# A change to a kernel

A Trainium2 kernel in Tile for eight cores. Each change is traced through the code before it is run; then its result is given, and at the end why.

## The inputs

From the reference program:

~~~python
D_MODEL = 1024
BATCH = 1
SEQ = 1024
DEPTH = 1
CHUNK = 64
EPS = 1e-6
DN_HEADS = 4
DN_DK = 128
DN_DV = 128
DN_QK_W = DN_HEADS * DN_DK
DN_V_W = DN_HEADS * DN_DV
DN_QKV_W = 2 * DN_QK_W + DN_V_W
CONV_WIDTH = 4
SWA_Q_HEADS = 8
SWA_KV_HEADS = 2
SWA_HEAD_DIM = 64
SWA_Q_W = SWA_Q_HEADS * SWA_HEAD_DIM
SWA_KV_W = SWA_KV_HEADS * SWA_HEAD_DIM
SWA_WINDOW = 128
SWA_WINDOW_CHUNKS = SWA_WINDOW // CHUNK
PEER_HEADS = 8
PEER_N_KEYS = 128
PEER_N_EXPERTS = PEER_N_KEYS * PEER_N_KEYS
PEER_D_KEY = 256
PEER_D_HALF = PEER_D_KEY // 2
PEER_TOPK = 16
PEER_TOKEN_BLOCK = 128
IN_SIZES = (DN_QKV_W, DN_HEADS, DN_HEADS, DN_V_W, SWA_Q_W, SWA_KV_W, SWA_KV_W, D_MODEL, D_MODEL)
IN_WIDTH = sum(IN_SIZES)
kernel_name = 'hybrid_deltanet_swa_peer_block'
_drawn_inputs = setup_float32
def setup_float32(seed: int = 0) -> dict:
    key = jax.random.key(0)
    ks = jax.random.split(key, 24)
    f32 = jnp.float32
    L = DEPTH
    D = D_MODEL
    def nrm(k, shape, scale):
        return jax.random.normal(k, shape, f32) * scale
    dt = jnp.exp(jax.random.uniform(ks[8], (L, DN_HEADS), f32, math.log(1e-3), math.log(1e-1)))
    return {
        'x': nrm(ks[0], (BATCH, SEQ, D), 1.0),
        'c': nrm(ks[1], (BATCH, D), 1.0),
        'ada_w': nrm(ks[2], (L, D, 6 * D), 0.5 * D ** -0.5),
        'ada_b': nrm(ks[3], (L, 6 * D), 0.02),
        'norm1_gain': 1.0 + nrm(ks[4], (L, D), 0.02),
        'w_in': nrm(ks[5], (L, D, IN_WIDTH), D ** -0.5),
        'conv_w': nrm(ks[6], (L, DN_QKV_W, CONV_WIDTH), CONV_WIDTH ** -0.5),
        'dn_a_log': jnp.log(jax.random.uniform(ks[7], (L, DN_HEADS), f32, 1.0, 16.0)),
        'dn_dt_bias': dt + jnp.log(-jnp.expm1(-dt)),
        'dn_out_gain': 1.0 + nrm(ks[9], (L, DN_DV), 0.02),
        'swa_sinks': nrm(ks[10], (L, SWA_Q_HEADS), 1.0),
        'w_dn_up': nrm(ks[11], (L, DN_V_W, D), DN_V_W ** -0.5),
        'w_swa_up': nrm(ks[12], (L, SWA_Q_W, D), SWA_Q_W ** -0.5),
        'w_out': nrm(ks[13], (L, D, D), D ** -0.5),
        'norm2_gain': 1.0 + nrm(ks[14], (L, D), 0.02),
        'peer_w_q': nrm(ks[15], (L, D, PEER_HEADS * PEER_D_KEY), D ** -0.5),
        'peer_sub_keys': nrm(ks[16], (L, PEER_HEADS, 2, PEER_N_KEYS, PEER_D_HALF), PEER_D_HALF ** -0.5),
        'peer_u': nrm(ks[17], (L, PEER_N_EXPERTS, D), D ** -0.5),
        'peer_v': nrm(ks[18], (L, PEER_N_EXPERTS, D), PEER_HEADS ** -0.5),
        'final_gain': 1.0 + nrm(ks[19], (D,), 0.02),
    }
def setup_float32(seed=0):
    import zlib
    import numpy as np
    out = dict(_drawn_inputs(seed))
    spreads = {}
    factors = {'ada_b': 3.793,
     'norm1_gain': 8.0,
     'dn_out_gain': 8.0,
     'swa_sinks': 8.0,
     'norm2_gain': 51.134,
     'final_gain': 7.845}
    for name, (base, spread) in spreads.items():
        noise = np.random.default_rng([zlib.crc32(name.encode()), seed]).standard_normal(out[name].shape)
        drawn = base * np.exp(spread * noise) if base else spread * noise
        out[name] = __import__('jax').numpy.asarray(drawn.astype(out[name].dtype))
    for name, factor in factors.items():
        out[name] = (out[name] * factor).astype(out[name].dtype)
    return out
def setup_inputs():
    return {k: jnp.asarray(v).astype(jnp.bfloat16) for k, v in setup_float32(0).items()}
~~~

## The kernel

This version passes the check below. Parts that the changes do not touch are left out, as marked.

~~~python
from contextlib import ExitStack
import ml_dtypes
import numpy as np
import concourse.bass as bass
from concourse import mybir
F32, BF, F16 = mybir.dt.float32, mybir.dt.bfloat16, mybir.dt.float16
I32, U32, U16 = mybir.dt.int32, mybir.dt.uint32, mybir.dt.uint16
ACT = mybir.ActivationFunctionType
ALU = mybir.AluOpType
AX = mybir.AxisListType.X
GROUPS = [list(range(8))]
ALL8 = ("core_a", "core_b", "hbm")
EPS = 1e-6
def input_shard_spec():
    return {
        "ada_w": (None, None, ALL8),
        "ada_b": (None, ALL8),
        "peer_u": (None, ALL8, None),
        "peer_v": (None, ALL8, None),
    }
def _consts():
    p = np.arange(128)[:, None]
# ... lines 23 to 39 left out
    flags[0, :, 1] = 1.0
    return cbf, cf16, cf32, flags
def kernel(tc, ins, outs):
    nc = tc.nc
    out = outs[0]
    pid = nc.partition_id()
    half = pid // 4
    head = pid % 4
    mm = nc.tensor.matmul
    act = nc.scalar.activation
    V = nc.vector
    G = nc.gpsimd
    with ExitStack() as top:
        cp = top.enter_context(tc.tile_pool(name="cp", bufs=1))
        psp = top.enter_context(tc.tile_pool(name="psp", bufs=8, space=bass.MemoryType.PSUM))
        def bank(shape, dt=F32):
            n = int(np.prod(shape[1:]))
            t = psp.tile([128, 2048 // mybir.dt.size(dt)], dt, tag="bank", name="bank")
            ap = t[:, 0:n]
            if len(shape) == 3:
                ap = ap.rearrange("p (a b) -> p a b", a=shape[1])
            return ap
        ncopy = [0]
        def evac(o, i):
            ncopy[0] += 1
            if ncopy[0] % 2:
                V.tensor_copy(o, i)
            else:
                nc.scalar.copy(o, i)
        a_cbf, a_cf16, a_cf32, a_fl = _consts()
        cbf = cp.tile([128, 640], BF, name="cbf")
        cf16 = cp.tile([128, 512], F16, name="cf16")
        cf32 = cp.tile([128, 384], F32, name="cf32")
        flg = cp.tile([128, 2], F32, name="flg")
        vec = cp.tile([32, 128], BF, name="vec")
        p1 = ExitStack()
        pa = p1.enter_context(tc.tile_pool(name="pa", bufs=1))
        pz = p1.enter_context(tc.tile_pool(name="pz", bufs=2))
        pw = p1.enter_context(tc.tile_pool(name="pw", bufs=4))
        pfx = ExitStack()
        pf = pfx.enter_context(tc.tile_pool(name="pf", bufs=1))
        pex = ExitStack()
        pe = pex.enter_context(tc.tile_pool(name="pe", bufs=1, side="right"))
        ada = pe.tile([128, 8, 768], BF, name="ada")
# ... lines 84 to 95 left out
        id16, maskd, masko, iota = (cf16[:, i * 128:(i + 1) * 128] for i in range(4))
        id32, triu, ones32 = (cf32[:, i * 128:(i + 1) * 128] for i in range(3))
        mhalf = cp.tile([128, 8], F32, name="mhalf")
        G.memset(mhalf[:], -0.5)
        xh = pe.tile([128, 5, 1024], BF, name="xh")
# ... lines 101 to 105 left out
        wqkv = pf.tile([128, 8, 384], BF, name="wqkv")
        for ct in range(3):
            nc.sync.dma_start(wqkv[:, :, ct * 128:(ct + 1) * 128], win[:, :, bass.ds(ct * 512 + head * 128, 128)])
        wab = pf.tile([128, 8, 8], BF, name="wab")
        nc.scalar.dma_start(wab[:], win[:, :, 1536:1544])
        cw = pa.tile([128, 3, 4], BF, name="cw")
        for ct in range(3):
            nc.scalar.dma_start(cw[:, ct, :], ins["conv_w"][0][bass.ds(ct * 512 + head * 128, 128), :])
        adt = pa.tile([128, 8], BF, name="adt")
        nc.scalar.dma_start(adt[:, 0:4], ins["dn_a_log"][0, :].partition_broadcast(128))
        nc.scalar.dma_start(adt[:, 4:8], ins["dn_dt_bias"][0, :].partition_broadcast(128))
        snk = pa.tile([128, 8], BF, name="snk")
        nc.scalar.dma_start(snk[:], ins["swa_sinks"][0, :].partition_broadcast(128))
        gdn128 = pa.tile([128, 128], BF, name="gdn128")
        nc.scalar.dma_start(gdn128[:], ins["dn_out_gain"][0, :].partition_broadcast(128))
        xown = cp.tile([128, 1024], BF, name="xown")
        nc.scalar.dma_start(xown[:], xin[bass.ds(pid * 128, 128), :])
        fgb = cp.tile([128, 1024], BF, name="fgb")
        nc.scalar.dma_start(fgb[:], ins["final_gain"][:].partition_broadcast(128))
        def wblock(c0, n):
            t = pw.tile([128, 4096], BF, tag="wblk", name="wblk")
            v = t[:, 0:8 * n].rearrange("p (a b) -> p a b", a=8)
            nc.sync.dma_start(v, win[:, :, c0:c0 + n])
            return v
        pvec = bank([128, 30], BF)
        nc.tensor.transpose(pvec, vec[0:30, :], id_bf[0:30, 0:30])
        vT = cp.tile([128, 30], F32, name="vT")
        V.tensor_copy(vT[:], pvec)
        sc = pa.tile([128, 8], F16, name="sc")
# ... lines 135 to 139 left out
        modo = cp.tile([128, 6], F32, name="modo")
        V.tensor_tensor(modo[:], pmod, vT[:, 24:30], ALU.add)
        modr = cp.tile([128, 8, 6], F32, name="modr")
        def allgather(dst, src, pat):
            with tc.collective(replica_groups=GROUPS, shared_outs=[dst], sems=1) as cc:
                (recv,) = cc.sems
                inc = cc.remote_dma_broadcast_einops(dst, src, remote_sem=recv, repeat=pat)
                cc.wait_inc(recv, inc, acquire=[dst])
        def alltoall(dst, src, pat):
            with tc.collective(replica_groups=GROUPS, shared_outs=[dst], sems=1) as cc:
                (recv,) = cc.sems
                inc = cc.remote_dma_broadcast_einops(dst, src, remote_sem=recv, rearrange=pat)
                cc.wait_inc(recv, inc, acquire=[dst])
        allgather(modr[:], modo[:], "R p f -> S p R f")
        mod = modr[:].rearrange("p a b -> p (a b)")
        gs1 = cp.tile([128, 8], F32, name="gs1")
        V.scalar_tensor_tensor(gs1[:], mod[:, 8:16], 1.0, vT[:, 8:16], ALU.add, ALU.mult)
        gs2 = cp.tile([128, 8], F32, name="gs2")
        V.scalar_tensor_tensor(gs2[:], mod[:, 32:40], 1.0, vT[:, 16:24], ALU.add, ALU.mult)
        hT = pf.tile([128, 8, 576], F16, name="hT")
        ptb = [bank([128, 2, 512], F16) for _ in range(4)]
        pth = bank([128, 8, 64], F16)
        ssq = pa.tile([128, 5], F32, name="ssq")
        rs = pa.tile([128, 5], F32, name="rs")
        for i in range(5):
            n = 64 if i == 0 else 128
            xi = xh[0:n, i, :]
            junk = pe.tile([128, 1024], BF, tag="junk", name="junk", bufs=2)
# ... lines 168 to 173 left out
            xn = pe.tile([128, 1024], F16, tag="xn", name="xn", bufs=2)
# ... lines 175 to 180 left out
        for k in range(8):
            if k % 2:
                act(hT[:, k, 64:576], ptb[k // 2][:, k % 2, :], ACT.Identity, bias=mod[:, k:k + 1], scale=gs1[:, k:k + 1])
                act(hT[:, k, 0:64], pth[:, k, :], ACT.Identity, bias=mod[:, k:k + 1], scale=gs1[:, k:k + 1])
            else:
                V.tensor_scalar(hT[:, k, 64:576], ptb[k // 2][:, k % 2, :], gs1[:, k:k + 1], mod[:, k:k + 1], ALU.mult, ALU.add)
                V.tensor_scalar(hT[:, k, 0:64], pth[:, k, :], gs1[:, k:k + 1], mod[:, k:k + 1], ALU.mult, ALU.add)
        hO = pa.tile([128, 8, 192], F16, name="hO")
        G.tensor_copy(hO[:], hT[:, :, bass.ds(head * 128, 192)])
        diag = pf.tile([128, 12, 128], BF, name="diag")
        for ct in range(3):
            for j in range(4):
                G.tensor_scalar(diag[:, ct * 4 + j, :], id_bf, cw[:, ct, j:j + 1], None, ALU.mult)
        pab = bank([128, 4, 8])
        for c in range(4):
            for k in range(8):
                mm(pab[:, c, :], hT[:, k, 64 + c * 128:192 + c * 128], wab[:, k, :], start=k == 0, stop=k == 7)
        abs_ = pa.tile([128, 4, 8], F32, name="abs_")
        V.tensor_copy(abs_[:], pab)
        av = pa.tile([128, 4], F32, name="av")
        bv = pa.tile([128, 4], F32, name="bv")
        hd = pa.tile([128, 2], F32, name="hd")
# ... lines 203 to 206 left out
        beta = pa.tile([128, 4], F32, name="beta")
        nbeta = pa.tile([128, 4], F32, name="nbeta")
# ... lines 209 to 213 left out
        for ct in range(3):
# ... lines 215 to 219 left out
            pre = pf.tile([128, 516], F16, name=f"pre{ct}")
            V.tensor_scalar(pre[:, 0:3], phalo[:, ct, 0:3], flg[:, 0:1], None, ALU.mult)
            evac(pre[:, 3:515], pp)
            pc = bank([128, 512])
            for j in range(4):
                mm(pc, diag[:, ct * 4 + j, :], pre[:, j:j + 512], start=j == 0, stop=j == 3)
            y = pf.tile([128, 512], F16, name=f"yT{ct}")
            act(y[:], pc, ACT.Silu)
            yT.append(y)
        sp1 = pa.tile([128, 4], F32, name="sp1")
        sp2 = pa.tile([128, 4], F32, name="sp2")
        ld = pa.tile([128, 4], F32, name="ld")
        V.tensor_scalar(av[:], av[:], hd[:, 1:2], None, ALU.add)
        V.scalar_tensor_tensor(sp1[:], av[:], -1.0, av[:], ALU.mult, ALU.min)
        act(sp1[:], sp1[:], ACT.Exp)
        act(sp2[:], sp1[:], ACT.Ln, bias=1.0)
        V.scalar_tensor_tensor(sp2[:], av[:], 0.0, sp2[:], ALU.max, ALU.add)
        ea = pa.tile([128, 1], F32, name="ea")
        act(ea[:], hd[:, 0:1], ACT.Exp)
        V.tensor_scalar(ld[:], sp2[:], ea[:, 0:1], -1.0, ALU.mult, ALU.mult)
        onesbf = cp.tile([128, 128], BF, name="onesbf")
        G.memset(onesbf[:], 1.0)
        epst = cp.tile([128, 2], F32, name="epst")
# ... lines 243 to 245 left out
        for ct in range(2):
            sq = pf.tile([128, 512], BF, name=f"sq{ct}")
# ... lines 248 to 250 left out
            lr = pf.tile([128, 512], F32, name=f"lr{ct}")
            act(lr[:], pq, ACT.Ln, bias=epst[:, 0:1])
            if ct == 0:
                act(lr[:], lr[:], ACT.Exp, scale=-0.5, bias=epst[:, 1:2])
            else:
                act(lr[:], lr[:], ACT.Exp, scale=-0.5)
            n = pa.tile([128, 512], F16, name=f"nT{ct}")
            V.tensor_tensor(n[:], yT[ct][:], lr[:], ALU.mult)
            nT.append(n)
        qT, kT = nT
        vTt = yT[2]
        pkn = bank([128, 4, 128], F16)
        pvn = bank([128, 4, 128], F16)
        for c in range(4):
            nc.tensor.transpose(pkn[:, c, :], kT[:, c * 128:(c + 1) * 128], id16)
            nc.tensor.transpose(pvn[:, c, :], vTt[:, c * 128:(c + 1) * 128], id16)
        kN = pa.tile([128, 4, 128], F16, name="kN")
        vN = pa.tile([128, 4, 128], F16, name="vN")
# ... lines 269 to 273 left out
        gg = pa.tile([128, 16], F32, name="gg")
        V.tensor_scalar(gg[:, 0:4], pg[:, 0:4], -1.0, None, ALU.mult)
        V.tensor_tensor(gg[:, 4:8], pg[:, 4:8], gg[:, 0:4], ALU.add)
        eg = pa.tile([128, 12], F32, name="eg")
# ... lines 278 to 286 left out
        eG = pa.tile([128, 512], F32, name="eG")
        act(eG[:], pgb.rearrange("p a b -> p (a b)"), ACT.Exp)
        gam = pa.tile([128, 4, 128], F32, name="gam")
        for c in range(4):
            act(gam[:, c, :], pgm[:, c, :], ACT.Exp, bias=gg[:, c:c + 1])
        qdT = pa.tile([128, 512], F16, name="qdT")
        V.tensor_tensor(qdT[:], qT[:], eG[:], ALU.mult)
        ke = pa.tile([128, 4, 128], F16, name="ke")
        kd = pa.tile([128, 4, 128], F16, name="kd")
# ... lines 296 to 304 left out
        tz = pa.tile([128, 4, 128], F16, name="tz")
        for c in range(4):
            V.scalar_tensor_tensor(tz[:, c, :], pgr[:, c, :], nbeta[:, c:c + 1], gam[:, c, :], ALU.mult, ALU.mult)
        aT = pa.tile([128, 4, 128], F16, name="aT")
        V.tensor_tensor(aT[:], pqk, gam[:], ALU.mult)
        def ztile(tag):
            return pz.tile([128, 4, 128], F16, tag=tag, name=tag, bufs=1 if tag in ("zo", "Pt", "Wt", "TT") else 2)
        def bc4(m):
            return m.unsqueeze(1).to_broadcast([128, 4, 128])
        z, zo = ztile("z"), ztile("zo")
        V.tensor_tensor(z[:], tz[:], bc4(maskd), ALU.mult)
        G.tensor_tensor(zo[:], tz[:], bc4(masko), ALU.mult)
        P = ztile("P")
        G.tensor_tensor(P[:], z[:], bc4(id16), ALU.add)
        def transp4(src, tag):
            pt = bank([128, 4, 128], F16)
            for c in range(4):
                nc.tensor.transpose(pt[:, c, :], src[:, c, :], id16)
            t = ztile(tag)
            evac(t[:], pt)
            return t
        def mul4(pairs, tag):
            pt = bank([128, 4, 128])
            for c in range(4):
                for i, (a, b) in enumerate(pairs):
                    mm(pt[:, c, :], a if a is id16 else a[:, c, :], b[:, c, :], start=i == 0, stop=i == len(pairs) - 1)
            t = ztile(tag)
            evac(t[:], pt)
            return t
        zt = transp4(z, "zt")
        for lvl in range(5):
# ... lines 336 to 339 left out
            P = mul4([(id16, P), (zt, P)], "P")
        Pt = transp4(P, "Pt")
        Wt = mul4([(zo, Pt)], "Wt")
        TT = mul4([(id16, P), (Wt, P)], "TT")
# ... lines 344 to 348 left out
        u2 = pa.tile([128, 4, 256], F32, name="u2")
# ... lines 350 to 352 left out
        wT = pa.tile([128, 4, 128], F16, name="wT")
        nc.scalar.copy(wT[:], pwt)
        st32 = pz.tile([128, 256], F32, tag="st32", name="st32")
        st16 = pz.tile([128, 256], F16, tag="st16", name="st16")
# ... lines 357 to 359 left out
        ol = pa.tile([128, 4, 128], F32, name="ol")
        rT = pa.tile([128, 4, 128], F16, name="rT")
        for c in range(4):
# ... lines 363 to 365 left out
            vn = pz.tile([128, 256], F16, tag="vn", name="vn")
# ... lines 367 to 374 left out
            n16 = pz.tile([128, 256], F16, tag="st16", name="st16")
            V.scalar_tensor_tensor(n16[:], st32[:], eg[:, 4 + c:5 + c], ps2, ALU.mult, ALU.add)
            if c < 3:
                n32 = pz.tile([128, 256], F32, tag="st32", name="st32")
                V.scalar_tensor_tensor(n32[:], st32[:], eg[:, 4 + c:5 + c], ps2, ALU.mult, ALU.add)
                st32 = n32
            st16 = n16
            nc.scalar.copy(ol[:, c, :], po[:, 0:128])
            nc.scalar.copy(rT[:, c, :], po[:, 128:256])
        sall = pa.tile([128, 8, 128], F16, name="sall")
        allgather(sall[:], st16[:, 0:128], "R p f -> S p R f")
        sin = pa.tile([128, 128], F16, name="sin")
        V.tensor_scalar(sin[:].unsqueeze(1), sall[:, bass.ds(head, 1), :], flg[:, 0:1], None, ALU.mult)
        osend = pa.tile([128, 8, 128], F16, name="osend")
        G.memset(osend[:], 0.0)
        pof = bank([128, 4, 128])
        for c in range(4):
            mm(pof[:, c, :], rT[:, c, :], sin[:], start=True, stop=True)
        V.tensor_tensor(osend[:, bass.ds(half * 4, 4), :], pof, ol[:], ALU.add)
        orcv = pa.tile([128, 8, 128], F16, name="orcv")
        alltoall(orcv[:], osend[:], "R p S f -> S p R f")
        pex.close()
        pfx.close()
        pr_ = top.enter_context(tc.tile_pool(name="pr_", bufs=1, side="right", reuse_waits="tile"))
        UT = pr_.tile([128, 16, 8, 128], BF, tag="UT", name="UT")
        pl = p1.enter_context(tc.tile_pool(name="pl", bufs=1, reuse_waits="tile"))
# ... lines 401 to 406 left out
        sqT = pl.tile([128, 4, 128], F16, name="sqT")
# ... lines 408 to 413 left out
        skT = pl.tile([128, 2, 2, 192], F16, name="skT")
# ... lines 415 to 422 left out
        sv = pl.tile([128, 2, 128], F16, name="sv")
# ... lines 424 to 426 left out
        smask = pl.tile([128, 192], BF, name="smask")
        V.scalar_tensor_tensor(smask[:], swh, flg[:, 1:2], swm, ALU.mult, ALU.add)
        nmx = pl.tile([128, 8], F32, name="nmx")
        den = pl.tile([128, 8], F32, name="den")
        snf = pl.tile([128, 8], F32, name="snf")
# ... lines 432 to 441 left out
        ngm = pl.tile([128, 8], F32, name="ngm")
        V.tensor_scalar(ngm[:], nmx[:], -1.0, None, ALU.mult)
        pr = pl.tile([128, 8, 192], F16, name="pr")
# ... lines 445 to 448 left out
        es = pl.tile([128, 8], F32, name="es")
# ... lines 450 to 453 left out
        prT = pl.tile([128, 8, 2, 128], F16, name="prT")
        G.memset(prT[64:128, :, 1, :], 0.0)
        for hb in range(2):
            pt0 = bank([128, 4, 128], F16)
            pt1 = bank([128, 4, 128], F16)
            for h in range(4):
                nc.tensor.transpose(pt0[:, h, :], pr[:, hb * 4 + h, 0:128], id16)
                nc.tensor.transpose(pt1[0:64, h, :], pr[:, hb * 4 + h, 128:192], id16)
            evac(prT[:, hb * 4:hb * 4 + 4, 0, :], pt0)
            evac(prT[0:64, hb * 4:hb * 4 + 4, 1, :], pt1[0:64])
        pos = bank([128, 8, 64])
        for h in range(8):
            kv = slice((h // 4) * 64, (h // 4 + 1) * 64)
            mm(pos[:, h, :], prT[:, h, 0, :], sv[:, 0, kv], start=True, stop=False)
            mm(pos[:, h, :], prT[:, h, 1, :], sv[:, 1, kv], start=False, stop=True)
        osw = pl.tile([128, 8, 64], F16, name="osw")
        V.tensor_tensor(osw[:], pos, den[:].unsqueeze(2).to_broadcast([128, 8, 64]), ALU.mult)
        oswT = pl.tile([128, 4, 128], F16, name="oswT")
        pt = bank([128, 4, 128], F16)
        oswf = osw[:].rearrange("p a b -> p (a b)")
        for i in range(4):
            nc.tensor.transpose(pt[:, i, :], oswf[:, i * 128:(i + 1) * 128], id16)
        evac(oswT[:], pt)
        def tok_proj(c0):
            w = wblock(c0, 512)
            p = bank([128, 512])
            for k in range(8):
                mm(p, hO[:, k, 64:192], w[:, k, :], start=k == 0, stop=k == 7)
            return p
        pzz = tok_proj(1544)
        zth = pl.tile([128, 512], F32, name="zth")
        gz = pl.tile([128, 4, 128], F32, name="gz")
# ... lines 486 to 489 left out
        sgd = pl.tile([128, 1024], F32, name="sgd")
        sgs = pl.tile([128, 1024], F32, name="sgs")
# ... lines 492 to 496 left out
        def wstream(src, shape):
            t = pw.tile([128, 4096], BF, tag="wblk", name="wst")
            v = t[:].rearrange("p (a b) -> p a b", a=shape[0])
            nc.sync.dma_start(v, src)
            return v
        wsu = wstream(ins["w_swa_up"][0].rearrange("(k p) c -> p k c", p=128), (4, 1024))
        for n in range(2):
# ... lines 504 to 507 left out
        g1b = pl.tile([128, 1024], F32, name="g1b")
        g2b = cp.tile([128, 1024], F32, name="g2b")
        for (dst, base) in ((g1b, 16), (g2b, 40)):
            for n in range(2):
                p = bank([128, 4, 128])
                for i in range(4):
                    mm(p[:, i, :], mod[:, base + n * 4 + i:base + n * 4 + i + 1].to_broadcast([128, 128]), id32, start=True, stop=True)
                evac(dst[:, n * 512:(n + 1) * 512], p.rearrange("p a b -> p (a b)"))
        sk = pl.tile([128, 16, 128], BF, name="sk")
        nc.sync.dma_start(sk[:], ins["peer_sub_keys"][0].rearrange("h p n d -> n (h p) d"))
        sbT = pl.tile([128, 16, 128], BF, name="sbT")
        for i in range(2):
# ... lines 520 to 535 left out
        osq = pl.tile([128, 4, 128], F32, name="osq")
        V.tensor_tensor(osq[:], oh, oh, ALU.mult)
        oss = pl.tile([128, 4], F32, name="oss")
# ... lines 539 to 542 left out
        og = pl.tile([128, 4, 128], F16, name="og")
        V.tensor_tensor(og[:], osq[:], oss[:].unsqueeze(2).to_broadcast([128, 4, 128]), ALU.mult)
        ogT = pl.tile([128, 4, 128], F16, name="ogT")
        pt = bank([128, 4, 128], F16)
# ... lines 547 to 549 left out
        mg = pl.tile([128, 1024], F16, name="mg")
        mgT = pl.tile([128, 8, 128], F16, name="mgT")
        for n in range(2):
# ... lines 553 to 556 left out
            V.tensor_tensor(sgd[:, s], p, sgd[:, s], ALU.mult)
            V.tensor_tensor(mg[:, s], sgd[:, s], sgs[:, s], ALU.add)
            pt = bank([128, 4, 128], F16)
            for i in range(4):
                nc.tensor.transpose(pt[:, i, :], mg[:, n * 512 + i * 128:n * 512 + (i + 1) * 128], id16)
            evac(mgT[:, n * 4:n * 4 + 4, :], pt)
        x1 = cp.tile([128, 1024], F32, name="x1")
        xss = cp.tile([128, 4], F32, name="xss")
        for n in range(2):
            s = slice(n * 512, (n + 1) * 512)
            p = bank([128, 512])
            for k in range(8):
                mm(p, mgT[:, k, :], wou[n][:, k, :], start=k == 0, stop=k == 7)
            V.tensor_tensor(x1[:, s], p, g1b[:, s], ALU.mult)
            V.tensor_tensor(x1[:, s], x1[:, s], xown[:, s], ALU.add)
            act(sgd[:, s], x1[:, s], ACT.Square, accum_out=xss[:, n:n + 1])
        V.tensor_tensor(xss[:, 2:3], xss[:, 0:1], xss[:, 1:2], ALU.add)
        V.tensor_scalar(xss[:, 2:3], xss[:, 2:3], 1.0 / 1024, EPS, ALU.mult, ALU.add)
        G.tensor_tensor(xss[:, 3:4], xss[:, 2:3], mhalf[:, 0:1], ALU.pow)
        h2n = pl.tile([128, 1024], F16, name="h2n")
        V.tensor_scalar(h2n[:], x1[:], xss[:, 3:4], None, ALU.mult)
        h2T = cp.tile([128, 8, 128], F16, name="h2T")
        for n in range(2):
            pt = bank([128, 4, 128], F16)
            for i in range(4):
                k = n * 4 + i
                nc.tensor.transpose(pt[:, i, :], h2n[:, k * 128:(k + 1) * 128], id16)
            for i in range(4):
                k = n * 4 + i
                if i % 2:
                    act(h2T[:, k, :], pt[:, i, :], ACT.Identity, bias=mod[:, 24 + k:25 + k], scale=gs2[:, k:k + 1])
                else:
                    V.tensor_scalar(h2T[:, k, :], pt[:, i, :], gs2[:, k:k + 1], mod[:, 24 + k:25 + k], ALU.mult, ALU.add)
        h2A = cp.tile([128, 8, 1024], F16, name="h2A")
        allgather(h2A[:], h2T[:].rearrange("p a b -> p (a b)"), "R p f -> S p R f")
        scs = cp.tile([128, 16, 128], F32, name="scs")
        wqv = ins["peer_w_q"][0].rearrange("(k p) c -> p k c", p=128)
        for b in range(4):
            wq = wstream(wqv[:, :, b * 512:(b + 1) * 512], (8, 512))
            p = bank([128, 4, 128])
            for i in range(4):
                for k in range(8):
                    mm(p[:, i, :], wq[:, k, i * 128:(i + 1) * 128], h2T[:, k, :], start=k == 0, stop=k == 7)
            qp = pl.tile([128, 4, 128], F16, tag="qp", name="qp", bufs=2)
            evac(qp[:], p)
            p2 = bank([128, 4, 128])
            for i in range(4):
                mm(p2[:, i, :], qp[:, i, :], sbT[:, b * 4 + i, :], start=True, stop=True)
            nc.scalar.copy(scs[:, b * 4:b * 4 + 4, :], p2)
        p1.close()
        p2x = top.enter_context(tc.tile_pool(name="p2x", bufs=1, reuse_waits="tile"))
        p2b = top.enter_context(tc.tile_pool(name="p2b", bufs=2, reuse_waits="tile"))
        vsrc = ins["peer_v"][0].rearrange("(m p) d -> p m d", p=128)
        Vw0 = p2x.tile([128, 16, 512], BF, name="Vw0")
        for i in range(2):
            nc.sync.dma_start(Vw0[:, 8 * i:8 * i + 8, :], vsrc[:, 8 * i:8 * i + 8, 0:512])
        svl = p2x.tile([128, 16, 16], F32, name="svl")
        six = p2x.tile([128, 16, 16], U32, name="six")
        for r in range(16):
            V.max(svl[:, r, 0:8], scs[:, r, :])
            tmp = p2b.tile([128, 128], F32, tag="tmp", name="tmp")
            V.match_replace(tmp[:], svl[:, r, 0:8], scs[:, r, :], -3.0e38)
            V.max(svl[:, r, 8:16], tmp[:])
            V.max_index(six[:, r, 0:8], svl[:, r, 0:8], scs[:, r, :])
            V.max_index(six[:, r, 8:16], svl[:, r, 8:16], scs[:, r, :])
        sif = p2x.tile([128, 16, 16], F32, name="sif")
        V.tensor_copy(sif[:], six[:])
        sv4 = svl[:].rearrange("p (h s) k -> p h s k", s=2)
        si4 = sif[:].rearrange("p (h s) k -> p h s k", s=2)
        i1s = p2x.tile([128, 8, 16], F32, name="i1s")
        V.tensor_scalar(i1s[:], si4[:, :, 0, :], 128.0, 512.0, ALU.mult, ALU.add)
        NC_ = 50
        cand = p2x.tile([128, 8, NC_], F32, name="cand")
        code = p2x.tile([128, 8, NC_], F32, name="code")
# ... lines 631 to 638 left out
        cv = p2x.tile([128, 8, 16], F32, name="cv")
        for h in range(8):
            V.max(cv[:, h, 0:8], cand[:, h, :])
            tmp2 = p2b.tile([128, NC_], F32, tag="tmp2", name="tmp2")
            V.match_replace(tmp2[:], cv[:, h, 0:8], cand[:, h, :], -3.0e38)
            V.max(cv[:, h, 8:16], tmp2[:])
        m_bc = cv[:, :, 0:1].to_broadcast([128, 8, NC_])
        t_bc = cv[:, :, 15:16].to_broadcast([128, 8, NC_])
        e16 = p2x.tile([128, 8, 16], F32, name="e16")
        V.tensor_tensor(e16[:], cv[:], cv[:, :, 0:1].to_broadcast([128, 8, 16]), ALU.subtract)
        act(e16[:], e16[:], ACT.Exp)
        zs = p2x.tile([128, 8], F32, name="zs")
        V.tensor_reduce(zs[:], e16[:], AX, ALU.add)
        V.reciprocal(zs[:], zs[:])
        ec = p2x.tile([128, 8, NC_], F32, name="ec")
        V.tensor_tensor(ec[:], cand[:], m_bc, ALU.subtract)
        act(ec[:], ec[:], ACT.Exp)
        w16 = p2x.tile([128, 8, NC_], F16, name="w16")
        V.tensor_tensor(w16[:], ec[:], zs[:].unsqueeze(2).to_broadcast([128, 8, NC_]), ALU.mult)
        msk = p2x.tile([128, 8, NC_], F32, name="msk")
        V.tensor_tensor(msk[:], cand[:], t_bc, ALU.is_ge)
        ci = p2x.tile([128, 8, NC_], I32, name="ci")
        wi = p2x.tile([128, 8, NC_], I32, name="wi")
        V.tensor_copy(ci[:], code[:])
        V.tensor_copy(wi[:], w16[:].bitcast(U16))
        V.tensor_scalar(ci[:], ci[:], 15, None, ALU.logical_shift_left)
        V.tensor_tensor(ci[:], ci[:], wi[:], ALU.bitwise_or)
        key = p2x.tile([128, 8, NC_], F32, name="key")
        V.tensor_tensor(key[:], ci[:].bitcast(F32), msk[:], ALU.mult)
        ks = p2x.tile([128, 8, 16], F32, name="ks")
        for h in range(8):
            V.max(ks[:, h, 0:8], key[:, h, :])
            tmp2 = p2b.tile([128, NC_], F32, tag="tmp2", name="tmp2")
# ... lines 672 to 674 left out
        ti = p2x.tile([128, 3, 128], I32, name="ti")
        V.tensor_scalar(ti[:, 0, :], ki, 22, 255, ALU.logical_shift_right, ALU.bitwise_and)
        V.tensor_scalar(ti[:, 1, :], ki, 15, 127, ALU.logical_shift_right, ALU.bitwise_and)
        V.tensor_scalar(ti[:, 2, :], ki, 32767, None, ALU.bitwise_and)
        tf = p2x.tile([128, 3, 128], F16, name="tf")
        V.tensor_scalar(tf[:, 0, :], ti[:, 0, :], -4.0, None, ALU.add)
        V.tensor_copy(tf[:, 1, :], ti[:, 1, :])
        V.tensor_copy(tf[:, 2, :].bitcast(U16), ti[:, 2, :])
        ptf = bank([128, 3, 128], F16)
        for i in range(3):
            nc.tensor.transpose(ptf[:, i, :], tf[:, i, :], id16)
        tT = p2x.tile([128, 3, 128], F32, name="tT")
        V.tensor_copy(tT[:], ptf)
        gr = [p2x.tile([128, 2, 8, 512], F16, tag=f"gr{i}", name=f"gr{i}") for i in range(2)]
        TB = 8
        for tb in range(128 // TB):
            o1 = p2b.tile([128, TB, 128], F16, tag="o1", name="o1")
            o2 = p2b.tile([128, TB, 128], F16, tag="o2", name="o2")
            for t in range(TB):
                tt = tb * TB + t
                V.tensor_scalar(o1[:, t, :], iota, tT[:, 0, tt:tt + 1], None, ALU.is_equal)
                V.tensor_scalar(o2[:, t, :], iota, tT[:, 1, tt:tt + 1], tT[:, 2, tt:tt + 1], ALU.is_equal, ALU.mult)
            if tb % 4 == 0:
                gsend = p2b.tile([128, 128, 32], F16, tag="gsend", name="gsend")
            for q in range(TB // 4):
                p = bank([128, 4, 128])
                for t in range(4):
                    mm(p[:, t, :], o2[:, q * 4 + t, :], o1[:, q * 4 + t, :], start=True, stop=True)
                t0 = (tb * TB + q * 4) % 32
                evac(gsend[:, :, t0:t0 + 4].rearrange("p i t -> p t i"), p)
            if tb % 4 == 3:
                qq = tb // 4
                alltoall(gr[qq // 2][:, qq % 2, :, :], gsend[:].rearrange("p i t -> p (i t)").rearrange("p (s f) -> p s f", s=8), "R p S f -> S p R f")
        actT = p2x.tile([128, 16, 1024], F16, name="actT")
        h2v = h2A[:].rearrange("p r (k t) -> p k r t", k=8)
        for m in range(16):
            for n in range(2):
                p = bank([128, 512])
                for k in range(8):
                    mm(p, UT[:, m, k, :], h2v[:, k, 4 * n:4 * n + 4, :], start=k == 0, stop=k == 7)
                act(actT[:, m, n * 512:(n + 1) * 512], p, ACT.Gelu)
        av4 = actT[:].rearrange("p m (r t) -> p m r t", r=8)
        for qq in range(4):
            gv = gr[qq // 2][:, qq % 2, :, :].rearrange("p r (m t) -> p m r t", m=16)
            for m in range(16):
                a = av4[:, m, :, qq * 32:(qq + 1) * 32]
                V.tensor_tensor(a, a, gv[:, m, :, :], ALU.mult)
        Vw1 = pr_.tile([128, 16, 512], BF, tag="UT", name="Vw1")
        for i in range(2):
            nc.sync.dma_start(Vw1[:, 8 * i:8 * i + 8, :], vsrc[:, 8 * i:8 * i + 8, 512:1024])
        prec = p2x.tile([128, 2, 8, 512], F16, tag="gr0", name="prec")
        x2 = p2x.tile([128, 1024], F32, name="x2")
        fss = p2x.tile([128, 4], F32, name="fss")
        for n in range(2):
            s = slice(n * 512, (n + 1) * 512)
            part = p2b.tile([128, 8, 512], F16, tag="gsend", name="part")
            for j in range(8):
                p = bank([128, 512])
                for m in range(16):
                    mm(p, actT[:, m, j * 128:(j + 1) * 128], (Vw1 if n else Vw0)[:, m, :], start=m == 0, stop=m == 15)
                evac(part[:, j, :], p)
            alltoall(prec[:, n, :, :], part[:], "R p S f -> S p R f")
            p = bank([128, 512])
            for j in range(8):
                mm(p, id16, prec[:, n, j, :], start=j == 0, stop=j == 7)
            V.tensor_tensor(x2[:, s], p, g2b[:, s], ALU.mult)
            V.tensor_tensor(x2[:, s], x2[:, s], x1[:, s], ALU.add)
            jk = p2b.tile([128, 512], F32, tag="o1", name="jk")
            act(jk[:], x2[:, s], ACT.Square, accum_out=fss[:, n:n + 1])
        V.tensor_tensor(fss[:, 2:3], fss[:, 0:1], fss[:, 1:2], ALU.add)
        V.tensor_scalar(fss[:, 2:3], fss[:, 2:3], 1.0 / 1024, EPS, ALU.mult, ALU.add)
        G.tensor_tensor(fss[:, 3:4], fss[:, 2:3], mhalf[:, 0:1], ALU.pow)
        yo = p2x.tile([128, 1024], BF, name="yo")
        V.scalar_tensor_tensor(yo[:], x2[:], fss[:, 3:4], fgb[:], ALU.mult, ALU.mult)
        yall = p2x.tile([128, 8, 1024], BF, tag="gr1", name="yall")
        allgather(yall[:], yo[:], "R p f -> S p R f")
        nc.sync.dma_start(out[0].rearrange("(r p) d -> p r d", p=128), yall[:])
~~~

## The check

Each version is built for the chip and then run in the instruction-level simulator with its race detector on. The run must end, and the outputs must be finite and agree with the reference within bounds. A version can fail by a data race, a semaphore race, a deadlock, NaN or inf, wrong values, a read of memory that it has not written, or a refusal by the build. The simulator fills memory that was never written with NaN and refuses most reads of bytes that still belong to an earlier tile. Tile gives a tile its slot at its first write; tiles of one tag take their slots in the order in which the code first writes them, while other ready work may be reordered; a deadlock over slots is found when the kernel is built.

## Change 1, to the kernel above

~~~diff
--- before.py
+++ after.py
@@ -506,8 +506,7 @@
                 mm(p, oswT[:, i, :], wsu[:, i, n * 512:(n + 1) * 512], start=i == 0, stop=i == 3)
             V.tensor_tensor(sgs[:, n * 512:(n + 1) * 512], p, sgs[:, n * 512:(n + 1) * 512], ALU.mult)
         g1b = pl.tile([128, 1024], F32, name="g1b")
-        g2b = cp.tile([128, 1024], F32, name="g2b")
-        for (dst, base) in ((g1b, 16), (g2b, 40)):
+        for (dst, base) in ((g1b, 16),):
             for n in range(2):
                 p = bank([128, 4, 128])
                 for i in range(4):
@@ -587,8 +586,10 @@
                     act(h2T[:, k, :], pt[:, i, :], ACT.Identity, bias=mod[:, 24 + k:25 + k], scale=gs2[:, k:k + 1])
                 else:
                     V.tensor_scalar(h2T[:, k, :], pt[:, i, :], gs2[:, k:k + 1], mod[:, 24 + k:25 + k], ALU.mult, ALU.add)
-        h2A = cp.tile([128, 8, 1024], F16, name="h2A")
+        h2A = cp.tile([128, 8, 1024], F16, tag="h2A", name="h2A")
         allgather(h2A[:], h2T[:].rearrange("p a b -> p (a b)"), "R p f -> S p R f")
+        ms = ExitStack()
+        ms.enter_context(tc.manual_schedule(engines={mybir.EngineType.PE, mybir.EngineType.DVE, mybir.EngineType.Activation}))
         scs = cp.tile([128, 16, 128], F32, name="scs")
         wqv = ins["peer_w_q"][0].rearrange("(k p) c -> p k c", p=128)
         for b in range(4):
@@ -598,7 +599,7 @@
                 for k in range(8):
                     mm(p[:, i, :], wq[:, k, i * 128:(i + 1) * 128], h2T[:, k, :], start=k == 0, stop=k == 7)
             qp = pl.tile([128, 4, 128], F16, tag="qp", name="qp", bufs=2)
-            evac(qp[:], p)
+            nc.scalar.copy(qp[:], p)
             p2 = bank([128, 4, 128])
             for i in range(4):
                 mm(p2[:, i, :], qp[:, i, :], sbT[:, b * 4 + i, :], start=True, stop=True)
@@ -610,6 +611,17 @@
         Vw0 = p2x.tile([128, 16, 512], BF, name="Vw0")
         for i in range(2):
             nc.sync.dma_start(Vw0[:, 8 * i:8 * i + 8, :], vsrc[:, 8 * i:8 * i + 8, 0:512])
+        actT = p2x.tile([128, 16, 1024], F16, name="actT")
+        h2v = h2A[:].rearrange("p r (k t) -> p k r t", k=8)
+        sn = [0]
+        def s_units(cnt):
+            for _ in range(cnt):
+                m, n = sn[0] // 2, sn[0] % 2
+                sn[0] += 1
+                p = bank([128, 512])
+                for k in range(8):
+                    mm(p, UT[:, m, k, :], h2v[:, k, 4 * n:4 * n + 4, :], start=k == 0, stop=k == 7)
+                act(actT[:, m, n * 512:(n + 1) * 512], p, ACT.Gelu)
         svl = p2x.tile([128, 16, 16], F32, name="svl")
         six = p2x.tile([128, 16, 16], U32, name="six")
         for r in range(16):
@@ -646,22 +658,23 @@
         t_bc = cv[:, :, 15:16].to_broadcast([128, 8, NC_])
         e16 = p2x.tile([128, 8, 16], F32, name="e16")
         V.tensor_tensor(e16[:], cv[:], cv[:, :, 0:1].to_broadcast([128, 8, 16]), ALU.subtract)
-        act(e16[:], e16[:], ACT.Exp)
-        zs = p2x.tile([128, 8], F32, name="zs")
-        V.tensor_reduce(zs[:], e16[:], AX, ALU.add)
-        V.reciprocal(zs[:], zs[:])
         ec = p2x.tile([128, 8, NC_], F32, name="ec")
         V.tensor_tensor(ec[:], cand[:], m_bc, ALU.subtract)
+        s_units(12)
+        act(e16[:], e16[:], ACT.Exp)
         act(ec[:], ec[:], ACT.Exp)
-        w16 = p2x.tile([128, 8, NC_], F16, name="w16")
-        V.tensor_tensor(w16[:], ec[:], zs[:].unsqueeze(2).to_broadcast([128, 8, NC_]), ALU.mult)
         msk = p2x.tile([128, 8, NC_], F32, name="msk")
         V.tensor_tensor(msk[:], cand[:], t_bc, ALU.is_ge)
         ci = p2x.tile([128, 8, NC_], I32, name="ci")
         wi = p2x.tile([128, 8, NC_], I32, name="wi")
         V.tensor_copy(ci[:], code[:])
+        V.tensor_scalar(ci[:], ci[:], 15, None, ALU.logical_shift_left)
+        zs = p2x.tile([128, 8], F32, name="zs")
+        V.tensor_reduce(zs[:], e16[:], AX, ALU.add)
+        V.reciprocal(zs[:], zs[:])
+        w16 = p2x.tile([128, 8, NC_], F16, name="w16")
+        V.tensor_tensor(w16[:], ec[:], zs[:].unsqueeze(2).to_broadcast([128, 8, NC_]), ALU.mult)
         V.tensor_copy(wi[:], w16[:].bitcast(U16))
-        V.tensor_scalar(ci[:], ci[:], 15, None, ALU.logical_shift_left)
         V.tensor_tensor(ci[:], ci[:], wi[:], ALU.bitwise_or)
         key = p2x.tile([128, 8, NC_], F32, name="key")
         V.tensor_tensor(key[:], ci[:].bitcast(F32), msk[:], ALU.mult)
@@ -680,72 +693,90 @@
         V.tensor_scalar(tf[:, 0, :], ti[:, 0, :], -4.0, None, ALU.add)
         V.tensor_copy(tf[:, 1, :], ti[:, 1, :])
         V.tensor_copy(tf[:, 2, :].bitcast(U16), ti[:, 2, :])
+        s_units(5)
         ptf = bank([128, 3, 128], F16)
         for i in range(3):
             nc.tensor.transpose(ptf[:, i, :], tf[:, i, :], id16)
         tT = p2x.tile([128, 3, 128], F32, name="tT")
         V.tensor_copy(tT[:], ptf)
-        gr = [p2x.tile([128, 2, 8, 512], F16, tag=f"gr{i}", name=f"gr{i}") for i in range(2)]
-        TB = 8
-        for tb in range(128 // TB):
-            o1 = p2b.tile([128, TB, 128], F16, tag="o1", name="o1")
-            o2 = p2b.tile([128, TB, 128], F16, tag="o2", name="o2")
-            for t in range(TB):
-                tt = tb * TB + t
+        gr = [p2x.tile([128, 8, 512], F16, tag=f"gr{i % 2}", name=f"gr{i}") for i in range(4)]
+        gn = [0]
+        gs_ = [None]
+        def g_group():
+            g = gn[0]
+            if g == 32:
+                return
+            gn[0] += 1
+            o1 = p2b.tile([128, 4, 128], F16, tag="o1", name="o1", bufs=4)
+            o2 = p2b.tile([128, 4, 128], F16, tag="o2", name="o2", bufs=4)
+            for t in range(4):
+                tt = g * 4 + t
                 V.tensor_scalar(o1[:, t, :], iota, tT[:, 0, tt:tt + 1], None, ALU.is_equal)
                 V.tensor_scalar(o2[:, t, :], iota, tT[:, 1, tt:tt + 1], tT[:, 2, tt:tt + 1], ALU.is_equal, ALU.mult)
-            if tb % 4 == 0:
-                gsend = p2b.tile([128, 128, 32], F16, tag="gsend", name="gsend")
-            for q in range(TB // 4):
-                p = bank([128, 4, 128])
-                for t in range(4):
-                    mm(p[:, t, :], o2[:, q * 4 + t, :], o1[:, q * 4 + t, :], start=True, stop=True)
-                t0 = (tb * TB + q * 4) % 32
-                evac(gsend[:, :, t0:t0 + 4].rearrange("p i t -> p t i"), p)
-            if tb % 4 == 3:
-                qq = tb // 4
-                alltoall(gr[qq // 2][:, qq % 2, :, :], gsend[:].rearrange("p i t -> p (i t)").rearrange("p (s f) -> p s f", s=8), "R p S f -> S p R f")
-        actT = p2x.tile([128, 16, 1024], F16, name="actT")
-        h2v = h2A[:].rearrange("p r (k t) -> p k r t", k=8)
-        for m in range(16):
-            for n in range(2):
-                p = bank([128, 512])
-                for k in range(8):
-                    mm(p, UT[:, m, k, :], h2v[:, k, 4 * n:4 * n + 4, :], start=k == 0, stop=k == 7)
-                act(actT[:, m, n * 512:(n + 1) * 512], p, ACT.Gelu)
+            if g % 8 == 0:
+                gs_[0] = p2b.tile([128, 128, 32], F16, tag="gsend", name="gsend")
+            gsend = gs_[0]
+            p = bank([128, 4, 128])
+            for t in range(4):
+                mm(p[:, t, :], o2[:, t, :], o1[:, t, :], start=True, stop=True)
+            t0 = (g * 4) % 32
+            nc.scalar.copy(gsend[:, :, t0:t0 + 4].rearrange("p i t -> p t i"), p)
+            if g % 8 == 7:
+                alltoall(gr[g // 8][:], gsend[:].rearrange("p i t -> p (i t)").rearrange("p (s f) -> p s f", s=8), "R p S f -> S p R f")
         av4 = actT[:].rearrange("p m (r t) -> p m r t", r=8)
-        for qq in range(4):
-            gv = gr[qq // 2][:, qq % 2, :, :].rearrange("p r (m t) -> p m r t", m=16)
+        def gate_mul(q):
+            gv = gr[q][:].rearrange("p r (m t) -> p m r t", m=16)
             for m in range(16):
-                a = av4[:, m, :, qq * 32:(qq + 1) * 32]
+                a = av4[:, m, :, q * 32:(q + 1) * 32]
                 V.tensor_tensor(a, a, gv[:, m, :, :], ALU.mult)
+        for g in range(15):
+            s_units(1)
+            g_group()
+        gate_mul(0)
         Vw1 = pr_.tile([128, 16, 512], BF, tag="UT", name="Vw1")
         for i in range(2):
             nc.sync.dma_start(Vw1[:, 8 * i:8 * i + 8, :], vsrc[:, 8 * i:8 * i + 8, 512:1024])
-        prec = p2x.tile([128, 2, 8, 512], F16, tag="gr0", name="prec")
         x2 = p2x.tile([128, 1024], F32, name="x2")
         fss = p2x.tile([128, 4], F32, name="fss")
-        for n in range(2):
-            s = slice(n * 512, (n + 1) * 512)
-            part = p2b.tile([128, 8, 512], F16, tag="gsend", name="part")
+        yo = p2x.tile([128, 1024], BF, name="yo")
+        yall = cp.tile([128, 8, 1024], BF, tag="h2A", name="yall")
+        outv = out[0].rearrange("(r p) d -> p r d", p=128)
+        prec = {}
+        def finish_q(q):
+            P_ = slice(q * 32, (q + 1) * 32)
+            p = bank([128, 8, 32])
+            for r in range(8):
+                mm(p.rearrange("p a b -> p (a b)"), id16, prec[q][:, r, :], start=r == 0, stop=r == 7)
+            yg = p2b.tile([128, 8, 32], F32, tag="yg", name="yg")
+            V.tensor_tensor(yg[:], p, mod[:, 40:48].unsqueeze(2).to_broadcast([128, 8, 32]), ALU.mult)
+            for n in range(2):
+                s = slice(n * 512, (n + 1) * 512)
+                pt = bank([128, 4, 128])
+                for i in range(4):
+                    nc.tensor.transpose(pt[P_, i, :], yg[:, n * 4 + i, :], id32)
+                V.tensor_tensor(x2[P_, s], pt[P_].rearrange("p a b -> p (a b)"), x1[P_, s], ALU.add)
+                jk = p2b.tile([128, 512], BF, tag="jk", name="jk")
+                act(jk[P_, :], x2[P_, s], ACT.Square, accum_out=fss[P_, n:n + 1])
+            V.tensor_tensor(fss[P_, 2:3], fss[P_, 0:1], fss[P_, 1:2], ALU.add)
+            V.tensor_scalar(fss[P_, 2:3], fss[P_, 2:3], 1.0 / 1024, EPS, ALU.mult, ALU.add)
+            G.tensor_tensor(fss[P_, 3:4], fss[P_, 2:3], mhalf[P_, 0:1], ALU.pow)
+            V.scalar_tensor_tensor(yo[P_, :], x2[P_, :], fss[P_, 3:4], fgb[P_, :], ALU.mult, ALU.mult)
+            allgather(yall[P_, :, :], yo[P_, :], "R p f -> S p R f")
+            nc.sync.dma_start(outv[P_], yall[P_, :, :])
+        for q in range(4):
+            part = p2b.tile([128, 8, 8, 32], F16, tag="part", name="part")
             for j in range(8):
-                p = bank([128, 512])
+                g_group()
+                p = bank([128, 8, 32])
+                vw = Vw0 if j < 4 else Vw1
                 for m in range(16):
-                    mm(p, actT[:, m, j * 128:(j + 1) * 128], (Vw1 if n else Vw0)[:, m, :], start=m == 0, stop=m == 15)
-                evac(part[:, j, :], p)
-            alltoall(prec[:, n, :, :], part[:], "R p S f -> S p R f")
-            p = bank([128, 512])
-            for j in range(8):
-                mm(p, id16, prec[:, n, j, :], start=j == 0, stop=j == 7)
-            V.tensor_tensor(x2[:, s], p, g2b[:, s], ALU.mult)
-            V.tensor_tensor(x2[:, s], x2[:, s], x1[:, s], ALU.add)
-            jk = p2b.tile([128, 512], F32, tag="o1", name="jk")
-            act(jk[:], x2[:, s], ACT.Square, accum_out=fss[:, n:n + 1])
-        V.tensor_tensor(fss[:, 2:3], fss[:, 0:1], fss[:, 1:2], ALU.add)
-        V.tensor_scalar(fss[:, 2:3], fss[:, 2:3], 1.0 / 1024, EPS, ALU.mult, ALU.add)
-        G.tensor_tensor(fss[:, 3:4], fss[:, 2:3], mhalf[:, 0:1], ALU.pow)
-        yo = p2x.tile([128, 1024], BF, name="yo")
-        V.scalar_tensor_tensor(yo[:], x2[:], fss[:, 3:4], fgb[:], ALU.mult, ALU.mult)
-        yall = p2x.tile([128, 8, 1024], BF, tag="gr1", name="yall")
-        allgather(yall[:], yo[:], "R p f -> S p R f")
-        nc.sync.dma_start(out[0].rearrange("(r p) d -> p r d", p=128), yall[:])
+                    mm(p, vw[:, m, (j % 4) * 128:(j % 4 + 1) * 128], av4[:, m, :, q * 32:(q + 1) * 32], start=m == 0, stop=m == 15)
+                nc.scalar.copy(part[:, :, j, :], p)
+                if j == 5 and q < 3:
+                    gate_mul(q + 1)
+                if j == 4 and q > 0:
+                    finish_q(q - 1)
+            prec[q] = p2b.tile([128, 8, 256], F16, tag="prec", name="prec")
+            alltoall(prec[q][:], part[:].rearrange("p s j t -> p s (j t)"), "R p S f -> S p R f")
+        finish_q(3)
+        ms.close()
~~~

### Trace

1. The diff, in order.
 - `g2b` in `cp` is dropped; the gate loop now fills only `g1b`.
 - `h2A` gets tag `"h2A"`, to be shared later by `yall`.
 - `manual_schedule` fixes PE, DVE and Activation from `scs` to the end.
 - The `qp` evacuation moves to ACT.
 - `actT` and the UT matmuls move into `s_units`.
 - The `e16`/`ec`/`zs`/`w16`/`ci` lines are reordered.
 - `gr` becomes four half-size tiles on two tags. `o1`/`o2` become half-size with four slots; groups come from `g_group`.
 - The final stage runs per 32-token quarter `q`, with new tags `part`, `prec`, `yg`, `jk`; V is now the stationary operand.
 - Four partial allgathers go to `yall[P_]`, and four output DMAs follow.

2. `g2b`: is anything still reading it? Its only use was `V.tensor_tensor(x2[:, s], p, g2b[:, s], ...)`, which is removed. The new use is `mod[:, 40:48].unsqueeze(2)`. The old broadcast took `mod` column 40 + n*4 + i for features of block n*4+i, so column 40+j scales feature block j with the feature on the partition. The new `p` in `finish_q` has that layout, as step 7 shows.

3. Counts for `s_units`: 12 + 5 + 15 = 32, and unit sn maps to m = sn//2, n = sn%2. Unit 0 is (0,0), unit 16 is (8,0), unit 31 is (15,1). All of `actT` is written before `gate_mul(0)`, which follows the 15-trip loop. `UT` and `h2A` have their writes earlier in the code; the UT load itself is in left-out lines, but the old matmuls read the same bytes.

4. The selection lines: does any read now precede its write? `e16` is subtracted, then exponentiated on ACT after the 12 units, then reduced into `zs`; `w16` follows both `zs` and the `ec` exponential. `ci` is copied from `code`, shifted, and ORed with `wi`, which is copied from `w16`. Moving the shift before `wi` changes nothing, since it touches `ci` only. Values are unchanged.

5. `g_group` by hand. The loop runs g = 0..14; g=7 sends `gr[0]`. In q=0, j=0..7 run g=15..22, and g=15 at j=0 sends `gr[1]`; `gate_mul(1)` follows at j=5. In q=1, g=23 at j=0 sends `gr[2]` on tag `gr0`; the earlier holder's readers are `gate_mul(0)`, already emitted. `gate_mul(2)` follows at j=5. In q=2, g=31 sends `gr[3]` on `gr1`, whose old readers were `gate_mul(1)` in q=0. `gate_mul(3)` follows at j=5, and later calls return at `g == 32`. `gsend` has two slots: the tile started at g=16 needs only the send at g=7. Every slot request looks back at completed program order.

6. Could the fixed engine orders form a cycle? Banks: item i+8 on PE needs at most the ACT or DVE reads of the items up to i. Those reads come earlier in each reader's own order and wait on PE work up to i. The `g_group` matmul needs `o1`/`o2` from DVE, written just ahead; the fifth `o1` needs the first group's matmul, which precedes. The DVE `tT` copy waits for the transposes, which wait for `tf` written earlier on DVE. In `finish_q(q-1)`, called at j==4, PE needs `prec[q-1]`, sent after the ACT copies of the previous quarter. `part` and `prec` with two slots: q=2 needs the q=0 send and `finish_q(0)`, the latter run in q=1. All edges point backward in code order, and the eight cores run the same code, so no cycle appears. `qp` on ACT: copy b, then the `scs` copy b, matching PE's order.

7. The V stage in numbers. `vw[:, m, (j % 4)*128:...]` is [128 experts, 128 features]; `av4[:, m, :, q*32:(q+1)*32]` is [128, 8, 32], 256 columns; `p` is [128, 8, 32] fp32, 1 KiB of a bank. For j<4 Vw0 holds features 0..511, for j=7 Vw1 gives features 896..1023. `part[:, r, j, t]` is sent as slab r of 256 values to core r. `prec[:, R, (j t)]` is summed over R by `id16`, giving feature j*128+p, own token q*32+t. That closes the layout asked for in step 2. Is the gating complete for column block q? `gate_mul(q)` comes before quarter q, and the multiply for q+1 at j==5 touches other token columns than quarter q's matmuls read.

8. The transposes: `nc.tensor.transpose(pt[P_, i, :], yg[:, n*4+i, :], id32)`. Input [128, 32] fp32, output [32, 128] fp32, so dtypes agree. Output start partitions are 0, 32, 64, 96. The Trainium skill (TensorE page) ties the column tile to the output's start partition and names 0/32/64/96 as legal, so q=3 is within the rule. Four transposes fill one 2 KiB bank in one quadrant, none of them accumulating; `first_mm` clears bits, not data, so slice i survives slice i+1. DVE reads only `pt[P_]`, so the unwritten quadrants are never read.

9. Operands of the quarter tail. `x2[P_, s]`, `x1[P_, s]`, `fss[P_]`, `fgb[P_]` and `yo[P_]` all start on the same quadrant, so the two SBUF inputs of `scalar_tensor_tensor` agree, which is what the VectorE page asks. `x2` add has one PSUM input only. GpSimd's `pow` reads SBUF only. `accum_out` is fp32. `jk` is written and never read. Columns 0 and 1 of `fss[P_]` are both written before the sum.

10. `yall` in `h2A`'s slot: could a remote write land while another core still reads `h2A`? A core reaches `finish_q(0)` with `prec[0]` from all cores. Each of them sent its part after its quarter-0 matmuls, which follow all 32 units in PE's fixed order, and MATMULs complete in program order. So every core's `h2A` reads are over. Bytes match: 8*1024*2 = 16384 for both. Later quarters use disjoint partitions, and `acquire=[dst]` precedes each `outv[P_]` read of the same 32 partitions. `outv[P_]` covers rows r*128 + q*32.., four disjoint sets, all 1024 rows.

11. `Vw1` in `UT`'s slot waits for the last unit's reads; its first matmul use is at q=0, j=4, and the DMA is emitted before. `gate_mul(0)` does not depend on it.

12. Space per partition. Added: `part` 2*4096 = 8192, `prec` 2*4096 = 8192, `yg` 2*1024 = 2048, `jk` 2*1024 = 2048, total 20480. Removed: `gr` from 32768 to 16384 saves 16384, `g2b` 4096, total 20480. `o1`/`o2` go from two slots of 2048 to four of 1024, equal. `yall` and `actT` add nothing. The net is 0 in the last phase and minus 4096 in earlier ones.

13. Collectives grow to four for `prec` and four for `yall`, each with `sems=1` opened in its own block. Whether a 32-partition broadcast has further builder limits is not stated by the Trainium skill.

14. Weighing: no certain fault turned up. Riskiest are the partial-partition accesses at start 96, above all the transposes into `pt[P_]`, closed by the listed 96 start, and the reuse of `h2A` by `yall`, closed by the dependence of `finish_q(0)` on every core's parts. A residual chance lies with a build refusal of a partial-partition operand. The forecast is a pass.

Verdict before the run: it passes the check (chance of passing: 77 in 100).

### Result

The version passed the check.

## Why change 1 passed

A near version read memory that it had not written, or went out of bounds:

~~~text
concourse.bass_interp.WorkerFailure: Worker process crashed during simulation: 1 (exit code 1), 3 (exit code 1), 4 (exit code 1), 5 (exit code 1), 6 (exit code 1), 7 (exit code 1), 8 (exit code 1)
Worker 1 raised RuntimeError: Attempt to read data for sbuf tensor actT_1647 (id: 177) accessed memory that's potentially conflicting with
- wst_1504 (line 514, id: 170)
(The other workers' errors are in this exception's `raised`, and on stderr.)
~~~

From that version to this one (the hunks that bear on the fault; 13 others are left out):

~~~diff
--- before.py
+++ after.py
@@ -754,6 +733,5 @@
             s_units(1)
             g_group()
-            if g == 13:
-                gate_mul(0)
+        gate_mul(0)
         Vw1 = pr_.tile([128, 16, 512], BF, tag="UT", name="Vw1")
         for i in range(2):
~~~

The change holds most narrowly at the first in-place multiply of `actT`. `gate_mul(0)` reads `av4[:, m, :, 0:32]` for all sixteen m and all eight r, so it needs both halves of every row, hence all 32 units.

The units number 12, then 5, then one per trip of `for g in range(15)`. Only after g=14 has unit 31 (m=15, n=1) been written. In this version `gate_mul(0)` stands after that loop, so every byte it reads has a writer earlier in the code.

The near version called it under `if g == 13:`. By then 12 + 5 + 14 = 31 units had been issued. `actT[:, 15, 512:1024]` had no writer, and the multiply at m=15 reads r=4..7 there.

The message fits: a read of `actT` bytes still belonging to `wst`, the `pw` tile of the pool closed by `p1.close()`. It does not name the instruction, but by the count the multiply at m=15 is the only one in `gate_mul(0)` that reads bytes without an earlier writer. The 13 other hunks are not printed; the count of 31 takes the 12 and 5 units before the loop to be the same in both versions.

The deciding rule comes from the checker's statement: most reads of bytes that still belong to an earlier tile are refused. Tile orders a read only after writes already traced.

The trace in hindsight. Step 3 decided it: it counted 12 + 5 + 15 = 32 units and placed `gate_mul(0)` after the 15-trip loop, where the near version did not have it. The space total of step 12, 20480 added and 20480 removed, recounts correctly. Step 3 left the `UT` load to unprinted lines. Step 13 left builder limits on 32-partition broadcasts open, and step 14 kept a doubt about partial-partition operands; the pass settles both for the build and the simulator, with a chip not run.

To carry over. When a producer loop is split into units spread over other work, count the units issued before the first consumer and match them against the full range that consumer reads, last index included.
